# A change to a kernel

A Trainium2 kernel in raw Bass. Each change is traced through the code before it is run; then its result is given, and at the end why.

## The inputs

From the reference program:

~~~python
D_MODEL = 1024
BATCH = 1
SEQ = 4096
DEPTH = 1
DEC_BATCH = 8
DEC_SEQ = 16
PAST_LEN = 1024
CHUNK = 64
PLE_DIM = 256
H_A = 8
DK = 64
DV = 64
W_A = H_A * DV
QKV_A = 2 * H_A * DK + H_A * DV
CONV_W = 4
H_B = 8
D_B = 64
W_B = H_B * D_B
LEFT_CHUNKS = 8
BAND_PAST = LEFT_CHUNKS * CHUNK
MAX_REL = 128
N_REL = 2 * MAX_REL + 1
D_MIX = W_A + W_B
SPLIT_SIZES = (QKV_A, H_A, H_A, W_A, W_B, W_B, W_B, W_B)
D_PROJ = sum(SPLIT_SIZES)
EPS = 1e-6
kernel_name = 'hybrid_gdn_chunkband_streaming_step'
_drawn_inputs = setup_inputs
def setup_inputs(seed: int = 0) -> dict:
    key = jax.random.key(seed)
    ks = jax.random.split(key, 24)
    f32 = jnp.float32
    def nrm(k, shape, s):
        return jax.random.normal(k, shape, f32) * s
    wc = min(BAND_PAST, PAST_LEN)
    dt = jnp.exp(jax.random.uniform(ks[12], (DEPTH, H_A), f32, math.log(1e-3), math.log(1e-1)))
    return {
        'x_prompt': nrm(ks[0], (BATCH, SEQ, D_MODEL), 1.0),
        'x_sample': nrm(ks[1], (DEC_BATCH, DEC_SEQ, D_MODEL), 1.0),
        'state_conv': nrm(ks[2], (DEPTH, DEC_BATCH, CONV_W - 1, QKV_A), 1.0),
        'state_gdn': nrm(ks[3], (DEPTH, DEC_BATCH, H_A, DK, DV), 0.3),
        'cache_k': nrm(ks[4], (DEPTH, DEC_BATCH, wc, H_B, D_B), 1.0),
        'cache_v': nrm(ks[5], (DEPTH, DEC_BATCH, wc, H_B, D_B), 1.0),
        'p_prompt': nrm(ks[6], (DEPTH, BATCH, SEQ, PLE_DIM), 1.0),
        'p_sample': nrm(ks[7], (DEPTH, DEC_BATCH, DEC_SEQ, PLE_DIM), 1.0),
        'ln_g': 1.0 + nrm(ks[8], (DEPTH, D_MODEL), 0.05),
        'w_in': nrm(ks[9], (DEPTH, D_MODEL, D_PROJ), D_MODEL ** -0.5),
        'conv_w': nrm(ks[10], (DEPTH, CONV_W, QKV_A), CONV_W ** -0.5),
        'a_log': jnp.log(jax.random.uniform(ks[11], (DEPTH, H_A), f32, 1.0, 16.0)),
        'dt_bias': dt + jnp.log(-jnp.expm1(-dt)),
        'gdn_norm_g': 1.0 + nrm(ks[13], (DEPTH, DV), 0.05),
        'q_norm_g': 1.0 + nrm(ks[14], (DEPTH, D_B), 0.05),
        'k_norm_g': 1.0 + nrm(ks[15], (DEPTH, D_B), 0.05),
        'rel_bias': nrm(ks[16], (DEPTH, H_B, N_REL), 0.5),
        'w_out': nrm(ks[17], (DEPTH, D_MIX, D_MODEL), D_MIX ** -0.5),
        'w_ple_proj': nrm(ks[18], (DEPTH, PLE_DIM, D_MODEL), PLE_DIM ** -0.5),
        'ple_norm_g': 1.0 + nrm(ks[19], (DEPTH, D_MODEL), 0.05),
        'w_ple_gate': nrm(ks[20], (DEPTH, D_MODEL, D_MODEL), D_MODEL ** -0.5),
    }
def setup_inputs(seed=0):
    import zlib
    import numpy as np
    out = dict(_drawn_inputs(seed))
    spreads = {}
    factors = {'cache_k': 2.782,
     'gdn_norm_g': 3.034,
     'q_norm_g': 8.0,
     'rel_bias': 5.279,
     'ple_norm_g': 3.501}
    for name, (base, spread) in spreads.items():
        noise = np.random.default_rng([zlib.crc32(name.encode()), seed]).standard_normal(out[name].shape)
        drawn = base * np.exp(spread * noise) if base else spread * noise
        out[name] = jnp.asarray(drawn.astype(out[name].dtype))
    for name, factor in factors.items():
        out[name] = (out[name] * factor).astype(out[name].dtype)
    return out
~~~

## The kernel

This version passes the check below. Parts that the changes do not touch are left out, as marked.

~~~python
from contextlib import ExitStack
import concourse.bass as bass
import numpy as np
from concourse import mybir
F32 = mybir.dt.float32
F32R = mybir.dt.float32r
ACT = mybir.ActivationFunctionType
ALU = mybir.AluOpType
AX = mybir.AxisListType
P = 128
EPS = 1e-6
class Phase:
# ... lines 13 to 15 left out
    def sb(self, name, shape, dt=F32):
        return self.stack.enter_context(self.nc.sbuf_tensor(name, shape, dt))
    def ps(self, name, shape, dt=F32):
        return self.stack.enter_context(self.nc.psum_tensor(name, shape, dt))
    def sem(self, name):
        self.sems.append(self.nc.alloc_semaphore(name=name))
        return self.sems[-1]
# ... lines 23 to 28 left out
    for sem, value in regs:
# ... lines 30 to 43 left out
def load_weight(sp, k, stages, rows, there, lo_ok):
    if k >= len(stages):
        sp.wait_ge(lo_ok, k - len(stages) + 1)
    sp.dma_start(stages[k % len(stages)], rows).then_inc(there[k], 16)
def weight_hi(e, k, stages, hi, there, hi_ok):
    e.wait_ge(there[k], 16)
    e.activation(hi[k], stages[k % len(stages)], ACT.Copy).then_inc(hi_ok, 1)
def weight_lo(v, k, stages, hi, lo, hi_ok, lo_ok):
    v.wait_ge(hi_ok, k + 1)
    v.tensor_tensor(lo[k], stages[k % len(stages)], hi[k].bitcast(F32), ALU.subtract).then_inc(lo_ok, 1)
def slot(n):
    return n // 32 * 32 + n % 2 * 16 + n % 32 // 2
def project_a(nc, d, s):
    D, KT, QKV = s.D, s.D // P, s.QKV
    TILES = s.SEQ // P + 1
    BLOCKS = s.SEQ // (2 * P)
    G = QKV // P
    HA, N, HALO, TAPS = s.HA, 2 * P, s.CONVW - 1, s.CONVW
    C = s.DV
    PARTS, PCOLS, ROWS_S = 4, 32, 3
    MIDDLE = BLOCKS // 2
    SAMPLE = 2 * MIDDLE + 2
# ... lines 66 to 72 stand in the diff
    HALVES = len(PIECES) // 2
    with ExitStack() as stack:
        ph = Phase(nc, stack)
        w_hi = ph.sb("a_w_hi", [P, KT, QKV], F32R)
# ... lines 77 to 83 stand in the diff
        raw_s = [ph.sb(f"a_raw_s{i}", [P, P]) for i in range(ROWS_S)]
        raw = [ph.sb(f"a_raw{i}", [P, HALO + N]) for i in range(RING)]
        halo = ph.sb("a_halo", [P, G, HALO])
        act = [ph.sb(f"a_act{i}", [P, G, N]) for i in range(2)]
        kq = [ph.sb(f"a_kq{i}", [P, 512]) for i in range(2)]
        qsq = ph.sb("a_qsq", [P, PAIRS, N])
        ssq_rows = ph.sb("a_ssq_rows", [P, N])
        pair_ones = ph.sb("a_pair_ones", [P, 32])
        taps = ph.sb("a_taps", [P, TAPS, G])
        w_ab = ph.sb("a_w_ab", [P, KT, PCOLS])
        lnT = ph.sb("a_lnT", [P, KT])
        ident = ph.sb("a_ident", [P, P])
        ssq = ph.sb("a_ssq", [P, 2])
        var = ph.sb("a_var", [P, 2])
        rstd = ph.sb("a_rstd", [P, 2])
# ... lines 99 to 102 left out
        gate = ph.sb("a_gate", [2 * HA, N])
        gate_s = ph.sb("a_gate_s", [2 * HA, N])
        xa, na, u, en, ln_w, sp_, gc, beta = (ph.sb(f"a_{k}", [2 * HA, N]) for k in (
# ... lines 106 to 112 stand in the diff
        ln_in = ph.sem("a_ln_in")
        w_ab_in = ph.sem("a_w_ab_in")
# ... lines 115 to 119 left out
        rated = ph.sem("a_rated")
        w_in = [ph.sem(f"a_w_in{i}") for i in range(SLOTS)]
        w_hi_ok = ph.sem("a_w_hi_ok")
        w_lo_v = ph.sem("a_w_lo_v")
        w_lo_g = ph.sem("a_w_lo_g")
        x_in = [ph.sem(f"a_x_in{i}") for i in range(2)]
# ... lines 126 to 133 stand in the diff
        grp_ok = ph.sem("a_grp_ok")
        evac = ph.sem("a_evac")
# ... lines 136 to 144 left out
        rows_ok = ph.sem("a_rows_ok")
        rows_out = ph.sem("a_rows_out")
# ... lines 147 to 153 stand in the diff
        V_AB, S_AB = 10 + PARTS, 3
        stage = [act[1][:, :, :].rearrange("p g n -> p (g n)")[:, i * WIDEST:(i + 1) * WIDEST] for i in range(SLOTS)]
# ... lines 156 to 166 left out
        def sets_tiles(q):
            return [SAMPLE] if sets[q] is None else [t for t in tiles_of(sets[q]) if t != SAMPLE]
# ... lines 169 to 175 left out
        product_at = {(0, 2): [0, 1], (MIDDLE, 8): [SAMPLE]}
        for b in range(1, BLOCKS):
            for x, t in enumerate(t for t in tiles_of(b) if t != SAMPLE):
# ... lines 179 to 185 left out
        def lo_part(eng, m, done):
            k, a, b = PIECES[m]
            eng.wait_ge(w_hi_ok, m + 1)
            eng.tensor_tensor(w_lo[:, k, a:b], stage[m % SLOTS][:, 0:b - a], w_hi[:, k, a:b].bitcast(F32),
                              ALU.subtract).then_inc(done, 1)
        block = stack.enter_context(nc.Block())
        @block.sync
# ... lines 193 to 204 stand in the diff
                e = f % 2
                for c2 in range(2):
# ... lines 207 to 209 left out
            def store_rows(b):
                sp.wait_ge(rows_ok, b + 1)
                for p in range(PAIRS):
                    sp.dma_start(d.ssqT[p::PAIRS, b * N:(b + 1) * N], ssq_rows[32 * p:32 * p + 2, :])\
# ... lines 214 to 220 left out
            def store_gates(q):
                sp.wait_ge(ab_v, V_AB * (q + 1))
                b, n, ok = sets[q], N // C, ab_stored
# ... lines 224 to 227 left out
                for x, there in ((gc[0:HA, :], d.gcC), (beta[HA:2 * HA, :], d.betaC)):
                    for e in range(2):
# ... lines 230 to 238 stand in the diff
                sp.dma_start(stage[m % SLOTS][:, 0:b - a], d.w_in[k * P:(k + 1) * P, a:b]).then_inc(w_in[m % SLOTS], 16)
                if m == 12:
                    sp.dma_start(w_ab[:, :, :], d.w_in[:, QKV:QKV + PCOLS].rearrange("(k p) c -> p k c", p=P)).then_inc(w_ab_in, 16)
                if m == 5:
                    with nc.allow_non_contiguous_dma(reason="small per-channel constants, once"):
                        for j in range(TAPS):
                            sp.dma_start(taps[:, j, :], d.conv_w[j, :].rearrange("(g p) -> p g", p=P)).then_inc(consts, 16)
                        sp.wait_ge(cleared, 2)
                        sp.dma_start(dt_b[0:HA, :], d.dt_bias.rearrange("(h o) -> h o", o=1)).then_inc(consts, 16)
                        sp.dma_start(alog[0:HA, :], d.a_log.rearrange("(h o) -> h o", o=1)).then_inc(consts, 16)
                if m == 16:
                    load_x(2)
                    spill(0)
# ... lines 252 to 257 stand in the diff
                        store_kq(b - 1, f)
                        if b == MIDDLE:
                            store_s(f)
# ... lines 261 to 266 stand in the diff
                            store_s(g)
                    if b and x == 1:
# ... lines 269 to 278 left out
            with nc.allow_non_contiguous_dma(reason="three columns, once"):
                sp.wait_ge(halo_ok, G * BLOCKS)
                sp.dma_start(d.lastT.rearrange("(g p) t -> p g t", p=P), halo[:, :, :]).then_inc(last_rows, 16)
# ... lines 282 to 288 stand in the diff
            for i in range(ROWS_S):
                sp.wait_ge(rows_s[i], 16 * (G // ROWS_S))
        @block.gpsimd
        def _(pool):
            identity(pool, ident, filled)
# ... lines 294 to 301 left out
            def norm(t):
                a = t % 2
                pool.wait_ge(ssq_ok, t + 1)
# ... lines 305 to 310 stand in the diff
                if n >= RING:
                    pool.wait_ge(conv, TAPS * (n - RING + 1))
# ... lines 313 to 317 left out
                pool.tensor_copy(halo[:, g, :], x[:, N:]).then_inc(halo_ok, 1)
            def query_squares(b):
                x = act[b % 2][:, 0:PAIRS, :]
                pool.wait_ge(silu, G * b + PAIRS)
# ... lines 322 to 328 stand in the diff
            for b in range(BLOCKS):
                ahead = list(tiles_of(b + 1))
                for g in range(G):
                    halos(b, g)
                    if b == 0 and g < HALVES // 2:
# ... lines 334 to 343 stand in the diff
        def _(e):
            def square(t):
                e.wait_ge(x_in[t % 2], 16 * (t // 2 + 1))
# ... lines 347 to 361 stand in the diff
                e.activation(w_hi[:, k, a:b], stage[m % SLOTS][:, 0:b - a], ACT.Copy).then_inc(w_hi_ok, 1)
# ... lines 363 to 365 left out
            def take_kq(b, f):
# ... lines 367 to 370 left out
                e.activation(kq[f % 2][:, :], psK[:, :], ACT.Copy).then_inc(kq_ok, 1)
            def take_rows(b):
                e.wait_ge(rows_ps, b + 1)
                if b:
                    e.wait_ge(rows_out, 16 * PAIRS * b)
# ... lines 376 to 385 stand in the diff
                    split_hi(0)
# ... lines 387 to 390 left out
            def gates(kind, q):
                at, n = V_AB * q + PARTS, N if sets[q] is not None else P
                if kind == "exp":
                    e.wait_ge(ab_v, at + 2)
                    e.activation(u[:, :], na[:, :], ACT.Exp).then_inc(ab_s, 1)
                    e.activation(en[:, :], xa[:, :], ACT.Exp, scale=-1.0).then_inc(ab_s, 1)
# ... lines 397 to 399 left out
            for b in range(BLOCKS):
                ahead = list(tiles_of(b + 1))
                for g in range(G):
                    n = G * b + g
                    e.wait_ge(grp_ok, n + 1)
                    if b == MIDDLE:
                        if g >= ROWS_S:
                            e.wait_ge(rows_s[g % ROWS_S], 16 * (g // ROWS_S))
                        e.activation(raw_s[g % ROWS_S][:, :], psG[g % 4][:, N:N + P], ACT.Copy).then_inc(evac_s, 1)
                    if n >= RING:
                        e.wait_ge(conv, TAPS * (n - RING + 1))
                        e.wait_ge(halo_ok, n - RING + 1)
                    e.activation(raw[n % RING][:, HALO:], psG[g % 4][:, 0:N], ACT.Copy).then_inc(evac, 1)
# ... lines 413 to 420 left out
                        take_rows(b - 1)
# ... lines 422 to 443 stand in the diff
                        gates(*step)
# ... lines 445 to 447 left out
            take_rows(BLOCKS - 1)
# ... lines 449 to 461 stand in the diff
                        weights_ready(pe, first + k + 1)
                    last = matmul3(nc, out, w_hi[:, k, cols], w_lo[:, k, cols], xT_hi[b % 2][:, k, 0:n],
                                   xT_lo[b % 2][:, k, 0:n], k == 0, k == KT - 1)
                return last
            def gate_product(t):
                b, a = place(t)
                q = sets.index(None) if t == SAMPLE else sets.index(b)
                at = slice(0, P) if t == SAMPLE else slice(a * P, (a + 1) * P)
                pe.wait_ge(full_ok, t + 1)
# ... lines 471 to 474 left out
                if b >= 2:
# ... lines 476 to 482 stand in the diff
                a, x = f // 2, act[b % 2]
# ... lines 484 to 494 left out
            def query_sums(b):
                pe.wait_ge(qsq_ok, b + 1)
                q = sets.index(min(b + 1, BLOCKS - 1))
                pe.wait_ge(ab_v, V_AB * q + PARTS)
# ... lines 499 to 506 stand in the diff
                pe.wait_ge(lo_ok, own[-1] + 1)
                for g in range(G):
# ... lines 509 to 516 left out
                    if b and g < 4:
                        keys_queries(b - 1, g)
# ... lines 519 to 529 stand in the diff
                keys_queries(BLOCKS - 1, f)
            query_sums(BLOCKS - 1)
        @block.vector
        def _(v):
# ... lines 534 to 536 left out
            v.memset(gate_s[:, :], 1.0).then_inc(cleared, 1)
            v.wait_ge(cleared, 4)
# ... lines 539 to 557 stand in the diff
                x = raw[n % RING]
                v.wait_ge(evac, n + 1)
# ... lines 560 to 566 left out
                v.tensor_scalar(out, x[:, 0:N], taps[:, 0, g:g + 1], None, ALU.mult).then_inc(conv, 1)
                for j in range(1, TAPS):
                    v.wait_ge(conv, done + j)
                    v.scalar_tensor_tensor(out, x[:, j:j + N], taps[:, j, g:g + 1], out, ALU.mult, ALU.add).then_inc(conv, 1)
            def gates(kind, q):
                at = V_AB * q + PARTS - 1
                n, sample = (P, True) if sets[q] is None else (N, False)
                if kind == "sum":
                    v.wait_ge(ab_ok, ab_done(q))
# ... lines 576 to 578 left out
                    v.tensor_scalar(xa[:, 0:n], psAB[0:2 * HA, 0:n], dt_b[:, :], None, ALU.add).then_inc(ab_v, 1)
                    for x in range(1, PARTS):
                        v.wait_ge(ab_v, V_AB * q + x)
                        v.tensor_tensor(xa[:, 0:n], xa[:, 0:n], psAB[PCOLS * x:PCOLS * x + 2 * HA, 0:n], ALU.add).then_inc(ab_v, 1)
# ... lines 583 to 657 left out
    v, g, e, sp = [], [], [], []
# ... lines 659 to 721 left out
    when, at, left = {}, {k: 0 for k in lists}, {k: 0.0 for k in lists}
# ... lines 723 to 739 left out
def project_b(nc, d, s):
    D, KT = s.D, s.D // P
    TILES = s.SEQ // P + 1
# ... lines 743 to 746 left out
    C, HA = s.DV, s.HA
    CHUNKS = (TILES - 1) * P // C
    CC = CHUNKS // GROUPS
    LEAD, XBUFS, BANKS, STAGES, PRE, FILL, LAG = 2, 2, 5, 2, 4, 6, 3
# ... lines 751 to 777 left out
    with ExitStack() as stack:
        ph = Phase(nc, stack)
# ... lines 780 to 782 left out
        x_full = [ph.sb(f"b_x_full{i}", [P, KT, P]) for i in range(2)]
        xT_hi = [ph.sb(f"b_xT_hi{i}", [P, KT, P], F32R) for i in range(XBUFS)]
        xT_lo = [ph.sb(f"b_xT_lo{i}", [P, KT, P], F32R) for i in range(XBUFS)]
        ROWS = 3
        rows = [ph.sb(f"b_rows{i}", [P, W]) for i in range(ROWS)]
# ... lines 788 to 813 left out
        x_in = [ph.sem(f"b_x_in{i}") for i in range(XBUFS)]
        hi_ok = ph.sem("b_hi_ok")
        lo_ok = ph.sem("b_lo_ok")
# ... lines 817 to 823 left out
        gained = ph.sem("b_gained")
# ... lines 825 to 863 left out
        def recurrence(eng, counter, tmp, n, j, first, last, made, col=None):
            N, U = matrices(n)
# ... lines 866 to 868 left out
            if col is not None:
                if j == 1 or j % COPIED == 0:
                    block = slice(j // COPIED * COPIED, (j // COPIED + 1) * COPIED)
                    eng.tensor_copy(col[:, :, :], N[:, :, block].rearrange("p i j -> p j i")).then_inc(counter, 1)
# ... lines 873 to 876 left out
            for x, (c0, c1) in enumerate(parts):
# ... lines 878 to 882 left out
                eng.tensor_tensor(t, U[:, c0:c1, j:j + 1].to_broadcast([P, c1 - c0, L]),
                                  factor.unsqueeze(1).to_broadcast([P, c1 - c0, L]), ALU.mult).then_inc(counter, 1)
# ... lines 885 to 895 left out
        def _(sp):
            def load_x(n):
                if n >= 2:
                    sp.wait_ge(lo_ok, n - 1)
                sp.dma_start(x_full[n % 2][:, :, :], d.xT[visits[n][0]]).then_inc(x_in[n % 2], 16)
# ... lines 901 to 907 left out
            def store(u):
                n, seg = units[u]
                if u in gains:
                    sp.wait_ge(gained, gains.index(u) + 1)
# ... lines 912 to 918 left out
            def solve(u):
                for step in plan["sp"].get(u, ()):
# ... lines 921 to 954 left out
                    else:
                        sp.wait_ge(v_beta, n + 1)
                        sp.wait_ge(g_beta, 2 * (n + 1))
                        U = matrices(n)[1]
# ... lines 959 to 993 left out
        def _(pool):
# ... lines 995 to 999 left out
            def solve(u):
                for step in plan["g"].get(u, ()):
                    kind, n, x = (step + (0, 0))[:3]
                    N, U = matrices(n)
# ... lines 1004 to 1026 left out
                    else:
                        rows_x = slice(C // 2 + 16 * x, C // 2 + 16 * (x + 1))
                        pool.wait_ge(g_rec, rec_total(C // 2, C, n))
                        pool.tensor_tensor(U[:, rows_x, :], U[:, rows_x, :],
                                           betal[:, n, rows_x].unsqueeze(2).to_broadcast([P, 16, C]), ALU.mult).then_inc(g_beta, 1)
            for u in range(-PRE, 0):
                solve(u)
            def rstd(i):
# ... lines 1035 to 1041 left out
            def gain(u):
# ... lines 1043 to 1045 left out
                pool.tensor_tensor(out, out, norm_g[:, g:g + 1, :].to_broadcast([P, H, DB]), ALU.mult).then_inc(gained, 1)
# ... lines 1047 to 1055 left out
        def _(e):
            def weight(seg, k):
# ... lines 1058 to 1061 left out
                e.activation(w_hi[SLOT[seg]][:, k, :], there, ACT.Copy).then_inc(w_hi_ok, 1)
            def split_hi(n):
                e.wait_ge(x_in[n % 2], 16 * (n // 2 + 1))
                if n >= XBUFS:
                    e.wait_ge(prod, ends[n - XBUFS] + 1)
                e.activation(xT_hi[n % XBUFS][:, :, :], x_full[n % 2][:, :, :], ACT.Copy).then_inc(hi_ok, 1)
            def solve(u):
                for step in plan["e"].get(u, ()):
# ... lines 1070 to 1081 left out
                    else:
                        N, U = matrices(n)
# ... lines 1084 to 1089 left out
                        e.activation(U[:, part, :], N[:, :, part].rearrange("p i c -> p c i"), ACT.Copy).then_inc(s_ut, 1)
                        if x == 3:
                            e.wait_ge(filled, 2)
                            e.wait_ge(s_ut, 5 * n + 4)
                            e.activation(U[:, :, :].rearrange("p a b -> p (a b)")[:, ::C + 1], ones[:, :], ACT.Copy).then_inc(s_ut, 1)
# ... lines 1095 to 1102 left out
            for u, (n, seg) in enumerate(units):
# ... lines 1104 to 1106 left out
                if u < HEADS:
                    if u:
                        e.wait_ge(ms_ok, u)
                    e.activation(head_sq[:, :], psP[u % BANKS][:, :], ACT.Square).then_inc(sq_ok, 1)
# ... lines 1111 to 1137 left out
        def _(v):
# ... lines 1139 to 1147 left out
            def solve(u):
                for step in plan["v"].get(u, ()):
                    kind, n, x = (step + (0, 0))[:3]
                    N, U = matrices(n)
# ... lines 1152 to 1200 left out
            def scaled(i):
# ... lines 1202 to 1226 left out
M_NEG, M_NEG_S, M_EYE, M_BASE, M_LEVEL, M_OWN = 0, 1, 2, 3, 4, 10
# ... lines 1228 to 1249 left out
def delta(nc, d, s):
# ... lines 1251 to 1258 left out
    with ExitStack() as stack:
        ph = Phase(nc, stack)
        def some(name, shape, n=BUFS):
            return [ph.sb(f"d_{name}{i}", shape) for i in range(n)]
        ident = ph.sb("d_ident", [P, P])
# ... lines 1264 to 1270 left out
        rows = ph.sb("d_rows", [3 * H, s.SEQ])
# ... lines 1272 to 1290 left out
        psB = ph.ps("d_psB", [P, W])
# ... lines 1292 to 1397 left out
        def _(g):
# ... lines 1399 to 1406 left out
            def scaled(t):
# ... lines 1408 to 1632 left out
def delta_sample(nc, d, s, cache):
# ... lines 1634 to 1638 left out
    G, TAPS, HALO = s.QKV // P, s.CONVW, s.CONVW - 1
    R = NS * HALO
    BANK = 512
    RQ = 2 * TS
# ... lines 1643 to 1663 left out
    with ExitStack() as stack:
        ph = Phase(nc, stack)
        masks = ph.sb("e_masks", [P, M_OWN + 1, P])
        ident = ph.sb("e_ident", [P, P])
# ... lines 1668 to 1685 left out
        ssq, var, rn = (ph.sb(f"e_{k}", [P, 2 * H]) for k in ("ssq", "var", "rn"))
# ... lines 1687 to 1690 left out
        KT = ph.sb("e_KT", [P, PAIRS, P])
# ... lines 1692 to 1694 left out
        T, P1 = dd, base
# ... lines 1696 to 1701 left out
        ps = [ph.ps(f"e_ps{i}", [P, BANK]) for i in range(8)]
# ... lines 1703 to 1797 left out
        def _(pe):
            pe.wait_ge(raw_in, 16 * RAW)
            for_g(pe, "ident")
            def transposes(bank, src):
                for p in range(PAIRS):
                    last = nc.tensor.transpose(ps[bank][:, p * P:(p + 1) * P], src(p), ident[:, :])
                last.then_inc(t_ok, 1)
# ... lines 1805 to 1870 left out
            for h in range(H):
                for q, bank in enumerate((2, 3, 5, 6)):
                    rows = slice(q * RQ, (q + 1) * RQ)
# ... lines 1874 to 2041 left out
def attend(nc, d, s):
# ... lines 2043 to 2051 left out
    with ExitStack() as stack:
        ph = Phase(nc, stack)
        KT = ph.sb("f_KT", [P, PAIRS, s.SEQ])
# ... lines 2055 to 2070 left out
        ident = ph.sb("f_ident", [P, P])
# ... lines 2072 to 2157 left out
        def _(e):
            def probabilities(a, h):
# ... lines 2160 to 2165 left out
                e.activation(prob[h % 4][:, 0:n], neg[h % 2][:, 0:n], ACT.Exp, scale=-1.0, bias=low[a.b][:, h:h + 1],
                             accum_out=total[a.b][:, h:h + 1]).then_inc(prob_ok, 1)
# ... lines 2168 to 2208 left out
        def _(pe):
# ... lines 2210 to 2227 left out
            def scores(a, pair):
# ... lines 2229 to 2233 left out
                for at in range(0, n * P, CHUNK):
                    end = min(at + CHUNK, n * P)
                    for e in range(2):
                        rows = slice(e * C, (e + 1) * C)
# ... lines 2238 to 2368 left out
class SampleCache:
    BUFS = 3
    def __init__(self, nc, stack, s):
        W, KT = s.HB * s.DB, s.BAND // P
        def sb(name, shape):
            return stack.enter_context(nc.sbuf_tensor(name, shape, F32))
        self.rows = sb("g_rows", [P, 2 * W])
# ... lines 2376 to 2388 left out
    def load_first(self, sp, d, s):
        W, C, TS = s.HB * s.DB, s.DB, s.DECT
        fresh = slice(s.SEQ, s.SEQ + P)
        sp.dma_start(self.rows[:, :], d.rows_b[fresh, W:3 * W]).then_inc(self.rows_in, 16)
# ... lines 2393 to 2398 left out
def attend_sample(nc, d, s, cache):
# ... lines 2400 to 2403 left out
    KT, KEYS = s.BAND // P, s.BAND + TS
# ... lines 2405 to 2410 left out
    with ExitStack() as stack:
        ph = Phase(nc, stack)
        ph.sems += cache.sems
        rows, zb, k, v_ = cache.rows, cache.zb, cache.k, cache.v
# ... lines 2415 to 2429 left out
        ident, anti = ph.sb("g_ident", [P, P]), ph.sb("g_anti", [P, P])
# ... lines 2431 to 2449 left out
        def _(sp):
# ... lines 2451 to 2454 left out
            with nc.allow_non_contiguous_dma(reason="a mask of eight columns, once"):
                sp.dma_start(heads[:, :], d.masks[:, M_OWN, 0:H]).then_inc(consts, 16)
# ... lines 2457 to 2475 left out
        def _(e):
            def copies(b):
                for i in range(PAIRS // 2):
# ... lines 2479 to 2481 left out
                    e.activation(kT[b % 2][:, 2 * i, 0:s.BAND], ps_k[0][:, :], ACT.Copy).then_inc(kT_even, 1)
# ... lines 2483 to 2503 left out
        def _(pe):
# ... lines 2505 to 2536 left out
            def turn_prob(b):
# ... lines 2538 to 2543 left out
                nc.tensor.transpose(turn[0:TS, KT * P:(KT + 1) * P], prob[:, KT * P:], ident[:, :]).then_inc(turn_ps, 1)
# ... lines 2545 to 2570 left out
        def _(v):
# ... lines 2572 to 2586 left out
            v.tensor_copy(bias[:, 0:far], bias[:, far:far + 1].to_broadcast([P, far])).then_inc(start_ok, 1)
# ... lines 2588 to 2635 left out
def combine(nc, d, s):
    D, KT = s.D, s.D // P
# ... lines 2638 to 2640 left out
    TILES = s.SEQ // P + 1
# ... lines 2642 to 2646 left out
    with ExitStack() as stack:
        ph = Phase(nc, stack)
# ... lines 2649 to 2664 left out
        squares = ph.sb("h_squares", [P, D], mybir.dt.bfloat16)
        ssq, var, rstd, exponent = (ph.sb(f"h_{k}", [P, 1]) for k in ("ssq", "var", "rstd", "exponent"))
        ident = ph.sb("h_ident", [P, P])
        psT = ph.ps("h_psT", [P, D])
# ... lines 2669 to 2677 left out
        x_in = ph.sem("h_x_in")
# ... lines 2679 to 2706 left out
        def rows(prompt, sample, a):
# ... lines 2708 to 2712 left out
        def _(sp):
# ... lines 2714 to 2716 left out
            def load_x(a):
                sp.dma_start(x[:, :], rows(d.x_p, d.x_s, a)).then_inc(x_in, 16)
            def load_p(a):
                sp.dma_start(p_in_rows[a.b][:, :], rows(d.p_p, d.p_s, a)).then_inc(p_in[a.b], 16)
# ... lines 2721 to 2733 left out
            def iteration(a):
# ... lines 2735 to 2743 left out
                sp.dma_start(rows(d.y_p, d.y_s, a), y[a.b][:, :]).then_inc(stored[a.b], 16)
            pipeline(sp, iteration)
            for b in range(2):
                sp.wait_ge(stored[b], 16 * (1 + (TILES + 1 - b) // 2))
        @block.gpsimd
        def _(g):
# ... lines 2750 to 2752 left out
            def iteration(a):
                waits_apart(g, (filled, 3), [(e_sq, a.t + 1)])
                g.tensor_scalar(var[:, :], ssq[:, :], 1.0 / D, EPS, ALU.mult, ALU.add).then_inc(e_var, 1)
                g.wait_ge(e_var, a.t + 1)
                g.tensor_tensor(rstd[:, :], var[:, :], exponent[:, :], ALU.pow).then_inc(e_rstd, 1)
            pipeline(g, iteration)
        @block.scalar
        def _(sc):
            def split_weight(k):
                weight_hi(sc, k, stages, parts_hi, w_in, w_hi_ok)
            def split_m(a):
                sc.wait_ge(mT_ps, a.t + 1)
                sc.activation(mT_hi[:, :, :], psT[:, :].rearrange("p (k n) -> p k n", k=MT), ACT.Copy).then_inc(m_hi, 1)
# ... lines 2766 to 2771 left out
            def iteration(a):
                sc.wait_ge(hT_ps, a.t + 1)
                sc.activation(hT_hi[:, :, :], psT[:, :].rearrange("p (k n) -> p k n", k=KT), ACT.Copy).then_inc(h_hi, 1)
                sc.wait_ge(pT_ps, a.t + 1)
                sc.activation(pT_hi[:, :, :], psE[:, 0:s.PLE].rearrange("p (k n) -> p k n", k=PT), ACT.Copy).then_inc(p_hi, 1)
# ... lines 2777 to 2781 left out
                sc.activation(squares[:, :], psE[:, :], ACT.Square, accum_out=ssq[:, :]).then_inc(e_sq, 1)
# ... lines 2783 to 2844 left out
        def _(v):
# ... lines 2846 to 2856 left out
            def split_m(a):
                low(mT_lo, mT_hi, psT[:, :], m_hi, m_lo, a)
            def residual(a):
                v.wait_ge(x_in, 16 * (a.t + 1))
# ... lines 2861 to 2872 left out
            def iteration(a):
                low(hT_lo, hT_hi, psT[:, :], h_hi, h_lo, a)
# ... lines 2875 to 2882 left out
                for n in range(HALVES):
                    v.scalar_tensor_tensor(e[:, half(n)], psE[:, half(n)], rstd[:, :], gain[:, half(n)], ALU.mult, ALU.mult)\
# ... lines 2885 to 2894 left out
class Dram:
# ... lines 2896 to 2906 stand in the diff
    d.gdn_g, d.q_g, d.k_g, d.rel = gdn_norm_g[0], q_norm_g[0], k_norm_g[0], rel_bias[0]
    d.w_out, d.w_ple, d.ple_g, d.w_gate = w_out[0], w_ple_proj[0], ple_norm_g[0], w_ple_gate[0]
    (y_p, y_s, conv_p, gdn_p, k_p, v_p, conv_s, gdn_s, k_s, v_s) = outs
    d.y_p, d.y_s = y_p[0], y_s.rearrange("b t c -> (b t) c")
    d.conv_p, d.conv_s = conv_p[0, 0], conv_s[0].rearrange("b t c -> (b t) c")
    d.gdn_p, d.gdn_s = gdn_p[0, 0], gdn_s[0]
    d.k_p, d.v_p = k_p[0, 0].rearrange("t h c -> t (h c)"), v_p[0, 0].rearrange("t h c -> t (h c)")
    d.k_s, d.v_s = k_s[0].rearrange("b t h c -> (b t) (h c)"), v_s[0].rearrange("b t h c -> (b t) (h c)")
    def scratch(name, shape):
        return nc.dram_tensor(name, shape, F32, kind="Internal").ap()
    T = s.SEQ + P
    d.gcT = scratch("gcT", [s.HA, T])
    d.betaT = scratch("betaT", [s.HA, T])
    NCH, NT = s.SEQ // s.DV, s.SEQ // P
    d.qkvB = scratch("qkvB", [NT // 2, P, s.QKV // P, 2 * P])
    d.kq = scratch("kq", [NCH, s.HA, 2, s.DV, s.DV])
    d.UQ = scratch("UQ", [2, s.DV, NT, s.HA, 2, s.DV])
    d.gcC, d.betaC, d.ketr = (scratch(k, [NCH, s.HA, s.DV]) for k in ("gcC", "betaC", "ketr"))
    d.krow, d.qrow = (scratch(k, [NCH, s.HA, s.DV]) for k in ("krow", "qrow"))
    d.gt = scratch("gt", [NCH, s.HA])
    d.ssqT = scratch("ssqT", [s.HA, s.SEQ])
    d.lastT = scratch("lastT", [s.QKV, s.CONVW - 1])
    d.rawT_s = scratch("rawT_s", [s.QKV, P])
    d.mixed = scratch("mixed", [T, 2 * s.HB * s.DB])
    d.xT = scratch("xT", [T // P + 1, P, s.D // P, P])
    d.masks = masks
    s.EXT = 3 * P
    d.rel_ext = scratch("rel_ext", [s.HB, s.EXT])
    d.rows_b = scratch("rows_b", [T, 5 * s.HB * s.DB])
    project_a(nc, d, s)
    project_b(nc, d, s)
    delta(nc, d, s)
    with ExitStack() as stack:
        cache = SampleCache(nc, stack, s)
        delta_sample(nc, d, s, cache)
# ... lines 2942 to 2947 stand in the diff
    s.DECB, s.DECT, _ = inputs["x_sample"].shape
    _, s.CONVW, s.QKV = inputs["conv_w"].shape
    s.HA = inputs["a_log"].shape[1]
    _, s.HB, s.NREL = inputs["rel_bias"].shape
    _, _, s.BAND, _, s.DB = inputs["cache_k"].shape
    s.PLE = inputs["p_prompt"].shape[-1]
    s.DV = inputs["gdn_norm_g"].shape[1]
    return s
INPUTS = ("x_prompt", "x_sample", "state_conv", "state_gdn", "cache_k", "cache_v", "p_prompt", "p_sample", "ln_g", "w_in",
          "conv_w", "a_log", "dt_bias", "gdn_norm_g", "q_norm_g", "k_norm_g", "rel_bias", "w_out", "w_ple_proj",
          "ple_norm_g", "w_ple_gate")
def kernel(**inputs):
    import concourse.bacc as bacc
    from concourse.bass_utils import run_bass_kernel_spmd
    s = sizes(inputs)
    keep = min(s.BAND, s.SEQ)
    outputs = [(1, s.SEQ, s.D), (s.DECB, s.DECT, s.D), (1, 1, s.CONVW - 1, s.QKV), (1, 1, s.HA, s.DV, s.DV),
               (1, 1, keep, s.HB, s.DB), (1, 1, keep, s.HB, s.DB), (1, s.DECB, s.CONVW - 1, s.QKV),
               (1, s.DECB, s.HA, s.DV, s.DV), (1, s.DECB, s.DECT, s.HB, s.DB), (1, s.DECB, s.DECT, s.HB, s.DB)]
    nc = bacc.Bacc("TRN2", target_bir_lowering=False, num_devices=1)
    arrays = {f"in_{name}": np.ascontiguousarray(inputs[name]) for name in INPUTS}
# ... lines 2969 to 2974 stand in the diff
~~~

## The check

Each version is built for the chip and then run in the instruction-level simulator with its race detector on. The run must end, and the outputs must be finite and agree with the reference within bounds. A version can fail by a data race, a semaphore race, a deadlock, NaN or inf, wrong values, a read of memory that it has not written, or a refusal by the build. The simulator fills memory that was never written with NaN and refuses most reads of bytes that still belong to an earlier tile.

## Change 1, to the kernel above

~~~diff
--- before.py
+++ after.py
@@ -66,7 +66,7 @@
     order = list(range(SAMPLE)) + [TILES - 1] + list(range(SAMPLE, TILES - 1))
     sets = list(range(MIDDLE + 1)) + [None] + list(range(MIDDLE + 1, BLOCKS))
     PAIRS = HA // 2
-    RING, SLOTS = 6, 7
+    RING, SLOTS, XBUFS = 6, 7, 2
     CUTS = [0, 3 * P, 6 * P, 9 * P, QKV]
     PIECES = [(k, CUTS[i], CUTS[i + 1]) for i in range(4) for k in range(KT)]
     WIDEST = max(b - a for k, a, b in PIECES)
@@ -77,7 +77,7 @@
         w_lo = ph.sb("a_w_lo", [P, KT, QKV], F32R)
         x_raw = [ph.sb(f"a_x{i}", [P, D]) for i in range(2)]
         squares = ph.sb("a_squares", [P, D], mybir.dt.bfloat16)
-        x_full = [ph.sb(f"a_x_full{i}", [P, KT, P]) for i in range(2)]
+        x_full = [ph.sb(f"a_x_full{i}", [P, KT, P]) for i in range(XBUFS)]
         room = [N + P if b == MIDDLE % 2 else N for b in range(2)]
         xT_hi = [ph.sb(f"a_xT_hi{i}", [P, KT, room[i]], F32R) for i in range(2)]
         xT_lo = [ph.sb(f"a_xT_lo{i}", [P, KT, room[i]], F32R) for i in range(2)]
@@ -106,7 +106,7 @@
             "xa", "na", "u", "en", "ln_w", "softplus", "gc", "beta"))
         w, c = na, u
         nx, rx, g_, bden = sp_, c, ln_w, w
-        psT = ph.ps("a_psT", [P, KT * P])
+        psB = ph.ps("a_psB", [P, 512])
         psG = [ph.ps(f"a_psG{i}", [P, 512]) for i in range(4)]
         psAB = ph.ps("a_psAB", [P, 512])
         psK = ph.ps("a_psK", [P, 512])
@@ -126,8 +126,9 @@
         ssq_ok = ph.sem("a_ssq_ok")
         var_ok = ph.sem("a_var_ok")
         rstd_ok = ph.sem("a_rstd_ok")
-        scaled = ph.sem("a_scaled")
-        xT_ps = ph.sem("a_xT_ps")
+        xT_in = [ph.sem(f"a_xT_in{i}") for i in range(XBUFS)]
+        gained = ph.sem("a_gained")
+        rstd_ps = ph.sem("a_rstd_ps")
         full_ok = ph.sem("a_full_ok")
         hi_ok = ph.sem("a_hi_ok")
         lo_ok = ph.sem("a_lo_ok")
@@ -147,7 +148,7 @@
         ab_ok = ph.sem("a_ab_ok")
         ab_v = ph.sem("a_ab_v")
         ab_s = ph.sem("a_ab_s")
-        spilled = [ph.sem(f"a_spilled{i}") for i in range(2)]
+        spilled = [ph.sem(f"a_spilled{i}") for i in range(XBUFS)]
         stored = [ph.sem(f"a_stored{i}") for i in range(2)]
         ab_stored = ph.sem("a_ab_stored")
         last_rows = ph.sem("a_last_rows")
@@ -193,12 +194,19 @@
         def _(sp):
             def load_x(t):
                 if t >= 2:
-                    sp.wait_ge(xT_ps, t - 1)
+                    sp.wait_ge(ssq_ok, t - 1)
                 src = d.x_p[order[t] * P:(order[t] + 1) * P, :] if t != SAMPLE else d.x_s
                 sp.dma_start(x_raw[t % 2][:, :], src).then_inc(x_in[t % 2], 16)
+            def load_xT(t):
+                if t >= XBUFS:
+                    sp.wait_ge(spilled[t % XBUFS], 16 * (t // XBUFS))
+                    sp.wait_ge(lo_ok, t - XBUFS + 1)
+                    sp.wait_ge(ab_ok, t - XBUFS + 1)
+                src = d.xT_p[order[t] * P:(order[t] + 1) * P, :] if t != SAMPLE else d.xT_s
+                sp.dma_start(x_full[t % XBUFS][:, :, :], src.rearrange("p (k n) -> p k n", k=KT)).then_inc(xT_in[t % XBUFS], 16)
             def spill(t):
                 sp.wait_ge(full_ok, t + 1)
-                sp.dma_start(d.xT[order[t]], x_full[t % 2][:, :, :]).then_inc(spilled[t % 2], 16)
+                sp.dma_start(d.xT[order[t]], x_full[t % XBUFS][:, :, :]).then_inc(spilled[t % XBUFS], 16)
             def store_kq(b, f):
                 n = 4 * b + f
                 sp.wait_ge(kq_ok, n + 1)
@@ -230,9 +238,11 @@
                         sp.dma_start(there[n * b:n * (b + 1), e * PAIRS:(e + 1) * PAIRS].rearrange("n h i -> h n i"),
                                      x[e::2, :].rearrange("h (n i) -> h n i", n=n)).then_inc(ok, 16)
             load_x(0)
+            load_xT(0)
             with nc.allow_non_contiguous_dma(reason="small per-channel constants, once"):
                 sp.dma_start(lnT[:, :], d.ln_g.rearrange("(k p) -> p k", p=P)).then_inc(ln_in, 16)
             load_x(1)
+            load_xT(1)
             for m, (k, a, b) in enumerate(PIECES):
                 if m >= SLOTS:
                     weights_ready(sp, m - SLOTS + 1)
@@ -252,6 +262,7 @@
                 if m == 20:
                     load_x(3)
                     spill(1)
+            load_xT(2)
             for b in range(BLOCKS):
                 if b:
                     for f in range(4):
@@ -261,6 +272,8 @@
                 for x, t in enumerate(tiles_of(b + 1)):
                     if t + 2 < TILES:
                         load_x(t + 2)
+                    if t + 1 < TILES:
+                        load_xT(t + 1)
                     spill(t)
                     if b == MIDDLE:
                         for g in (range(4, 8), range(8, G))[x]:
@@ -282,7 +295,8 @@
             for i in range(2):
                 sp.wait_ge(stored[i], 16 * (BLOCKS // 2))
                 sp.wait_ge(kq_out[i], 32 * 2 * BLOCKS)
-                sp.wait_ge(spilled[i], 16 * ((TILES + 1 - i) // 2))
+            for i in range(XBUFS):
+                sp.wait_ge(spilled[i], 16 * ((TILES + XBUFS - 1 - i) // XBUFS))
             sp.wait_ge(rows_out, 16 * PAIRS * BLOCKS)
             sp.wait_ge(ab_stored, stores_of(len(sets)))
             sp.wait_ge(last_rows, 16)
@@ -305,6 +319,11 @@
                 pool.tensor_scalar(var[:, a:a + 1], ssq[:, a:a + 1], 1.0 / D, EPS, ALU.mult, ALU.add).then_inc(var_ok, 1)
                 pool.wait_ge(var_ok, t + 1)
                 pool.tensor_tensor(rstd[:, a:a + 1], var[:, a:a + 1], neg_half[:, a:a + 1], ALU.pow).then_inc(rstd_ok, 1)
+            def channel_gain(t):
+                x = x_full[t % XBUFS]
+                pool.wait_ge(xT_in[t % XBUFS], 16 * (t // XBUFS + 1))
+                pool.tensor_tensor(x[:, :, :], x[:, :, :], lnT[:, :].unsqueeze(2).to_broadcast([P, KT, P]), ALU.mult)\
+                    .then_inc(gained, 1)
             def halos(b, g):
                 n = G * b + g
                 x = raw[n % RING]
@@ -322,7 +341,10 @@
                 if b:
                     pool.wait_ge(rows_ps, b)
                 pool.tensor_tensor(qsq[:, :, :], x, x, ALU.mult).then_inc(qsq_ok, 1)
+            pool.wait_ge(ln_in, 16)
+            channel_gain(0)
             norm(0)
+            channel_gain(1)
             norm(1)
             for i in range(HALVES // 2):
                 lo_part(pool, 2 * i + 1, w_lo_g)
@@ -334,10 +356,13 @@
                         lo_part(pool, HALVES + 2 * g + 1, w_lo_g)
                     if g == 0 and ahead:
                         norm(ahead[0])
+                        channel_gain(ahead[0])
                     if g == 5 and len(ahead) > 1:
                         norm(ahead[1])
+                        channel_gain(ahead[1])
                     if g == 8 and len(ahead) > 2:
                         norm(ahead[2])
+                        channel_gain(ahead[2])
                     if g == 8:
                         query_squares(b)
         @block.scalar
@@ -347,15 +372,12 @@
                 if t:
                     e.wait_ge(ssq_ok, t)
                 e.activation(squares[:, :], x_raw[t % 2][:, :], ACT.Square, accum_out=ssq[:, t % 2:t % 2 + 1]).then_inc(ssq_ok, 1)
-            def scale(t):
-                e.wait_ge(rstd_ok, t + 1)
-                e.activation(x_raw[t % 2][:, :], x_raw[t % 2][:, :], ACT.Copy, scale=rstd[:, t % 2:t % 2 + 1]).then_inc(scaled, 1)
             def split_hi(t):
                 b, a = place(t)
                 e.wait_ge(full_ok, t + 1)
                 if b >= 2:
                     e.wait_ge(grp_ok, G * (b - 1))
-                e.activation(xT_hi[b % 2][:, :, a * P:(a + 1) * P], x_full[t % 2][:, :, :], ACT.Copy).then_inc(hi_ok, 1)
+                e.activation(xT_hi[b % 2][:, :, a * P:(a + 1) * P], x_full[t % XBUFS][:, :, :], ACT.Copy).then_inc(hi_ok, 1)
             def hi_part(m):
                 k, a, b = PIECES[m]
                 e.wait_ge(w_in[m % SLOTS], 16 * (m // SLOTS + 1))
@@ -376,10 +398,8 @@
                 e.activation(ssq_rows[:, :], psAB[:, N:], ACT.Copy).then_inc(rows_ok, 1)
             square(0)
             square(1)
-            scale(0)
             hi_part(0)
             hi_part(1)
-            scale(1)
             for m in range(2, HALVES):
                 hi_part(m)
                 if m == 4:
@@ -422,22 +442,16 @@
                     if ahead:
                         if g == 0:
                             square(ahead[0])
-                        if g == 1:
-                            scale(ahead[0])
                         if g == 4:
                             split_hi(ahead[0])
                     if len(ahead) > 1:
                         if g == 5:
                             square(ahead[1])
-                        if g == 6:
-                            scale(ahead[1])
                         if g == 9:
                             split_hi(ahead[1])
                     if len(ahead) > 2:
                         if g == 7:
                             square(ahead[2])
-                        if g == 9:
-                            scale(ahead[2])
                         if g == 11:
                             split_hi(ahead[2])
                     for step in gate_steps[b, g]:
@@ -449,13 +463,12 @@
         @block.tensor
         def _(pe):
             pe.wait_ge(filled, 7)
-            def transposes(t):
-                pe.wait_ge(scaled, t + 1)
+            def spread(t):
+                a = t % 2
+                pe.wait_ge(rstd_ok, t + 1)
                 if t:
                     pe.wait_ge(full_ok, t)
-                for k in range(KT):
-                    last = nc.tensor.transpose(psT[:, k * P:(k + 1) * P], x_raw[t % 2][:, k * P:(k + 1) * P], ident[:, :])
-                last.then_inc(xT_ps, 1)
+                nc.tensor.transpose(psB[:, 0:P], rstd[:, a:a + 1].to_broadcast([P, P]), ident[:, :]).then_inc(rstd_ps, 1)
             def product(out, cols, b, n, first):
                 for k in range(KT):
                     if first is not None:
@@ -476,7 +489,7 @@
                     pe.wait_ge(rows_ok, b if t == SAMPLE else b - 1)
                 for k0 in range(0, KT, PARTS):
                     for x in range(PARTS):
-                        last = nc.tensor.matmul(psAB[PCOLS * x:PCOLS * (x + 1), at], w_ab[:, k0 + x, :], x_full[t % 2][:, k0 + x, :],
+                        last = nc.tensor.matmul(psAB[PCOLS * x:PCOLS * (x + 1), at], w_ab[:, k0 + x, :], x_full[t % XBUFS][:, k0 + x, :],
                                                 start=k0 == 0, stop=k0 + PARTS == KT)
                 last.then_inc(ab_ok, 1)
             def keys_queries(b, f):
@@ -499,8 +512,8 @@
                 for p in range(PAIRS):
                     last = nc.tensor.matmul(psAB[32 * p:32 * (p + 1), N:], pair_ones[:, :], qsq[:, p, :], start=True, stop=True)
                 last.then_inc(rows_ps, 1)
-            transposes(0)
-            transposes(1)
+            spread(0)
+            spread(1)
             for b in range(BLOCKS):
                 own, ahead = tiles_of(b), list(tiles_of(b + 1))
                 n = P * len(own)
@@ -519,11 +532,11 @@
                     if b and g == 7:
                         query_sums(b - 1)
                     if g == 3 and ahead:
-                        transposes(ahead[0])
+                        spread(ahead[0])
                     if g == 8 and len(ahead) > 1:
-                        transposes(ahead[1])
+                        spread(ahead[1])
                     if g == 10 and len(ahead) > 2:
-                        transposes(ahead[2])
+                        spread(ahead[2])
                     for t in product_at.get((b, g), ()):
                         gate_product(t)
             for f in range(4):
@@ -539,19 +552,16 @@
             v.memset(gate[:, 0:N:C], 0.0).then_inc(cleared, 1)
             v.memset(gate_s[:, 0:N:s.DECT], 0.0).then_inc(cleared, 1)
             v.wait_ge(cleared, 6)
-            v.wait_ge(ln_in, 16)
             def full(t):
-                v.wait_ge(xT_ps, t + 1)
-                if t >= 2:
-                    v.wait_ge(spilled[t % 2], 16 * (t // 2))
-                    v.wait_ge(lo_ok, t - 1)
-                    v.wait_ge(ab_ok, t - 1)
-                v.tensor_tensor(x_full[t % 2][:, :, :], psT[:, :].rearrange("p (k n) -> p k n", k=KT),
-                                lnT[:, :].unsqueeze(2).to_broadcast([P, KT, P]), ALU.mult).then_inc(full_ok, 1)
+                x = x_full[t % XBUFS]
+                v.wait_ge(gained, t + 1)
+                v.wait_ge(rstd_ps, t + 1)
+                v.tensor_tensor(x[:, :, :], x[:, :, :], psB[:, 0:P].unsqueeze(1).to_broadcast([P, KT, P]), ALU.mult)\
+                    .then_inc(full_ok, 1)
             def split_lo(t):
                 b, a = place(t)
                 v.wait_ge(hi_ok, t + 1)
-                v.tensor_tensor(xT_lo[b % 2][:, :, a * P:(a + 1) * P], x_full[t % 2][:, :, :],
+                v.tensor_tensor(xT_lo[b % 2][:, :, a * P:(a + 1) * P], x_full[t % XBUFS][:, :, :],
                                 xT_hi[b % 2][:, :, a * P:(a + 1) * P].bitcast(F32), ALU.subtract).then_inc(lo_ok, 1)
             def convolve(b, g):
                 n = G * b + g
@@ -2896,11 +2906,12 @@
     pass
 class Sizes:
     pass
-def build(nc, args, outs, s, masks):
+def build(nc, args, outs, s, masks, columns):
     d = Dram()
     (x_prompt, x_sample, state_conv, state_gdn, cache_k, cache_v, p_prompt, p_sample, ln_g, w_in, conv_w, a_log,
      dt_bias, gdn_norm_g, q_norm_g, k_norm_g, rel_bias, w_out, w_ple_proj, ple_norm_g, w_ple_gate) = args
     d.x_p, d.x_s = x_prompt[0], x_sample.rearrange("b t c -> (b t) c")
+    d.xT_p, d.xT_s = columns["xT_p"], columns["xT_s"]
     d.ln_g, d.w_in, d.conv_w, d.a_log, d.dt_bias = ln_g[0], w_in[0], conv_w[0], a_log[0], dt_bias[0]
     d.state_conv, d.state_gdn, d.cache_k, d.cache_v = state_conv[0], state_gdn[0], cache_k[0], cache_v[0]
     d.p_p, d.p_s = p_prompt[0, 0], p_sample[0].rearrange("b t c -> (b t) c")
@@ -2942,6 +2953,15 @@
         attend_sample(nc, d, s, cache)
     attend(nc, d, s)
     combine(nc, d, s)
+def columns_first(rows):
+    T, N = rows.shape
+    tiles = np.reshape(rows, (T // P, P, N // P, P))
+    return np.ascontiguousarray(np.transpose(tiles, (0, 3, 2, 1)).reshape(T, N))
+def laid_out(inputs, s):
+    out = {}
+    out["xT_p"] = columns_first(inputs["x_prompt"][0])
+    out["xT_s"] = columns_first(np.reshape(inputs["x_sample"], (s.DECB * s.DECT, s.D)))
+    return out
 def sizes(inputs):
     s = Sizes()
     _, s.SEQ, s.D = inputs["x_prompt"].shape
@@ -2969,6 +2989,9 @@
     arrays["in_masks"] = delta_masks(s.DECT)
     args = [nc.dram_tensor(name, a.shape, F32, kind="ExternalInput").ap() for name, a in arrays.items()]
     outs = [nc.dram_tensor(f"out_{i}", shape, F32, kind="ExternalOutput").ap() for i, shape in enumerate(outputs)]
-    build(nc, args[:-1], outs, s, args[-1])
+    laid = laid_out(inputs, s)
+    columns = {name: nc.dram_tensor(f"in_{name}", a.shape, F32, kind="ExternalInput").ap() for name, a in laid.items()}
+    arrays.update({f"in_{name}": a for name, a in laid.items()})
+    build(nc, args[:len(INPUTS)], outs, s, args[-1], columns)
     r = run_bass_kernel_spmd(nc, [arrays], core_ids=[0])
     return tuple(r.results[0][f"out_{i}"] for i in range(len(outputs)))
~~~

### Trace

1. Hunks in diff order.
- `XBUFS = 2` is added; `x_full` and `spilled` now have `XBUFS` entries, so sizes are unchanged.
- `psT` (two banks) goes; `psB` (one bank) comes.
- Semaphores `scaled` and `xT_ps` go; `xT_in[2]`, `gained` and `rstd_ps` come.
- Sync: `load_x` waits on `ssq_ok`; `load_xT` is new, called for 0 and 1 at the start, for 2 after the weight loop, then for `t + 1` per tile; final `spilled` waits are regrouped.
- Pool: `channel_gain` multiplies `x_full` in place by `lnT`, after each `norm`, both in the prologue and in the block loop.
- Scalar: `scale` and its calls go; `x_full` is indexed by `XBUFS`.
- Tensor: `spread` replaces `transposes`, writing `psB[:, 0:P]`.
- Vector: `full` multiplies `x_full` in place by `psB`; its `spilled`, `lo_ok`, `ab_ok` and `ln_in` waits go.
- Host: `columns_first`, `laid_out`, `columns`, `d.xT_p`, `d.xT_s`.

2. PSUM. Seven banks are now named: `psB`, four `psG`, `psAB`, `psK`, against eight before. `a_psB` does not reuse a name in this function. SBUF sizes are the same. Space closes.

3. Layout. `columns_first` reshapes to (tile, n, k, p) and transposes by (0, 3, 2, 1) to (tile, p, k, n), then back to [T, N]. The DMA view `"p (k n) -> p k n"` of 128 rows therefore gives x[n, k*128+p] at [p, k, n], which is what the old transposes made. The arrays are created as `in_xT_p` and `in_xT_s` and filled in `arrays` before the run. `args[:len(INPUTS)]` and `args[-1]` still give the 21 inputs and the masks, because `args` is formed before `arrays.update`.

4. `spread`. The input is `rstd[:, a:a + 1].to_broadcast([P, P])`, so in[p, j] = rstd[p] and the transpose gives psB[j, p] = rstd[p]. Multiplying [p, k, n] by psB[p, n] scales column n by its token's rstd, as needed. The output is fp32 within one bank, and the vector instruction has one PSUM input and one SBUF input, which the Trainium skill's PSUM page allows. `spread(t)` waits for `full_ok` at t, so `full(t-1)` has left `psB`.

5. Can `norm(t+2)` overwrite `rstd[:, t % 2]` while `spread(t)` still reads it, now that `load_x` waits only on `ssq_ok`? `norm(t+2)` waits for `ssq_ok` at t+3, raised by `square(t+2)` on the scalar engine. With ahead = [2, 3] in block 0 and [4, 5] in block 1, `square(4)` comes after `split_hi(2)` at g = 4, and that waits for `full_ok` 3; `full(2)` waits for `rstd_ps` 3. In the block with three ahead tiles, `square(ahead[2])` at g = 7 follows `split_hi(ahead[0])` at g = 4. That wait closes the order, for `ssq` too. `x_raw` is read only by `square`, so `ssq_ok >= t - 1` covers `load_x(t)`.

6. `x_full` reuse. `load_xT(t)` waits for `spilled` of t-2, for `lo_ok` t-1 and for `ab_ok` t-1. For t = 2 that is `spilled[0] >= 16`, `lo_ok >= 1`, `ab_ok >= 1`. `split_hi(t-2)` is covered through `split_lo`, which waits for `hi_ok`. The readers are covered. `channel_gain` then waits for the DMA and `full` waits for `gained`. The data order closes.

7. Where does each wait stand on its queue? Pool first, in block 0. The prologue does `channel_gain(0)`, `norm(0)`, `channel_gain(1)`, `norm(1)`, then `lo_part` for i in 0..7, pieces 1, 3, ..., 15 (`HALVES` = 32 // 2 = 16, since KT = 8 and there are four cuts). The `xT_in` waits there are `[0] >= 16` and `[1] >= 16`, met by `load_xT(0)` and `load_xT(1)` before the weight loop. The prologue closes.

8. Pool, b = 0, g = 0: `halos(0, 0)`, then `lo_part(pool, 17, w_lo_g)`, then `norm(2)`, then `channel_gain(2)`. That last one runs `pool.wait_ge(xT_in[0], 16 * (2 // 2 + 1))`, so `xT_in[0] >= 32`. Only the second load into buffer 0, `load_xT(2)`, brings the value from 16 to 32. Pool pieces done by then: 8 + 1 = 9, the last being 17. Piece 19 is `HALVES + 2*1 + 1`, done at g = 1, behind this wait on the same queue.

9. Sync: where is `load_xT(2)`? The line stands after the `if m == 20:` block, at the indentation of `for b in range(BLOCKS):`, so it is issued only once all 32 weight pieces have been issued. Each piece with m >= `SLOTS` = 7 first runs `weights_ready(sp, m - SLOTS + 1)`. Hand run:
- m = 7: n = 1, piece 0 must be done.
- m = 16: n = 10, pieces 0 to 9. `load_x(2)` and `spill(0)` follow.
- m = 25: n = 19, pieces 0 to 18; the pool's last is 17, available.
- m = 26: n = 20, pieces 0 to 19; piece 19 is the pool's tenth.

The body of `weights_ready` is left out. The need is however visible: piece 26 goes to `stage[26 % 7]` = `stage[5]`, and piece 19 used `stage[19 % 7]` = `stage[5]`, which `lo_part(19)` on the pool still has to read. A load there needs that reader done, and the count `m - SLOTS + 1` = 20 names exactly that.

10. Does the cycle have a way out? Pool waits at `channel_gain(2)` for `load_xT(2)`. Sync cannot reach `load_xT(2)` before m = 26, which waits for the pool's piece 19. Pool cannot reach piece 19 before `channel_gain(2)` ends. A queue's later instruction cannot pass an earlier unmet wait. No third queue raises `xT_in` or `w_lo_g`, since `lo_part` with `w_lo_g` is called only from the pool code shown. Is `ahead` empty in block 0? With 16 blocks and MIDDLE = 8, tiles 0 and 1 are block 0's own, so `ahead` starts at tile 2, and `if g == 0 and ahead` holds. The earlier code had only `norm(2)` there, fed by `load_x(2)` at m = 16, so no such cycle existed.

11. Remaining places. `load_xT(2)` would also wait for `ab_ok >= 1`, the gate product at (0, 2), a further dependency, but the cycle in step 10 comes first. Final waits: `spilled[0] >= 16 * ((33+1)//2)` = 272 and `spilled[1] >= 256`, which match 17 and 16 tiles. Those close.

12. Weighing. The arithmetic, layout and buffer reuse hold. The fault is the ordering of `load_xT(2)` behind the weight loop against `channel_gain(2)` ahead of the pool's remaining `lo_part` calls, and it does not depend on timing. The forecast is a deadlock in block 0, with sync stopped at piece 26 and the pool at `xT_in[0] >= 32`. The one reservation is the unseen body of `weights_ready`.

Verdict before the run: it deadlocks (chance of passing: 4 in 100).

### Result

The version deadlocked.

~~~text
DeadlockException: Deadlock detected!
simulate(): machine quiescent with 24 timeline(s) still parked — deadlock:
  core 0 I-10127: parked on SemWait { wait: SyncWait { sync_type: semaphore, id: 134, ant_name: Some("a_halo_in"), wait_mode: sem_ge_imm, wait_value: Some(2), wait_reg: None }, receive_overhead_ns: 7 }
  core 0 I-134: parked on SemWait { wait: SyncWait { sync_type: semaphore, id: 118, ant_name: Some("a_w_lo_v"), wait_mode: sem_ge_imm, wait_value: Some(10), wait_reg: None }, receive_overhead_ns: 0 }
  core 0 I-2316: parked on SemWait { wait: SyncWait { sync_type: semaphore, id: 136, ant_name: Some("a_conv"), wait_mode: sem_ge_imm, wait_value: Some(8), wait_reg: None }, receive_overhead_ns: 8 }
[cut]
~~~

## Trying a fix

Steps 8 to 10 found it: `channel_gain(2)` blocks `halos(0, 1)` (`a_halo_in` 2), hence likely the vector's piece 18 (`a_w_lo_v` 10), stopping sync at piece 25, not 26. With two buffers `load_xT(20)` repeats it behind the sample's gate product; a third removes both, paid for by one `x_raw`.

~~~diff
--- before.py
+++ after.py
@@ -67,5 +67,5 @@
     sets = list(range(MIDDLE + 1)) + [None] + list(range(MIDDLE + 1, BLOCKS))
     PAIRS = HA // 2
-    RING, SLOTS, XBUFS = 6, 7, 2
+    RING, SLOTS, XBUFS = 6, 7, 3
     CUTS = [0, 3 * P, 6 * P, 9 * P, QKV]
     PIECES = [(k, CUTS[i], CUTS[i + 1]) for i in range(4) for k in range(KT)]
@@ -76,5 +76,5 @@
         w_hi = ph.sb("a_w_hi", [P, KT, QKV], F32R)
         w_lo = ph.sb("a_w_lo", [P, KT, QKV], F32R)
-        x_raw = [ph.sb(f"a_x{i}", [P, D]) for i in range(2)]
+        x_raw = [ph.sb("a_x0", [P, D])] * 2
         squares = ph.sb("a_squares", [P, D], mybir.dt.bfloat16)
         x_full = [ph.sb(f"a_x_full{i}", [P, KT, P]) for i in range(XBUFS)]
@@ -194,6 +194,6 @@
         def _(sp):
             def load_x(t):
-                if t >= 2:
-                    sp.wait_ge(ssq_ok, t - 1)
+                if t:
+                    sp.wait_ge(ssq_ok, t)
                 src = d.x_p[order[t] * P:(order[t] + 1) * P, :] if t != SAMPLE else d.x_s
                 sp.dma_start(x_raw[t % 2][:, :], src).then_inc(x_in[t % 2], 16)
@@ -244,4 +244,5 @@
             load_x(1)
             load_xT(1)
+            load_xT(2)
             for m, (k, a, b) in enumerate(PIECES):
                 if m >= SLOTS:
@@ -261,7 +262,5 @@
                     spill(0)
                 if m == 20:
-                    load_x(3)
                     spill(1)
-            load_xT(2)
             for b in range(BLOCKS):
                 if b:
@@ -271,7 +270,6 @@
                             store_s(f)
                 for x, t in enumerate(tiles_of(b + 1)):
-                    if t + 2 < TILES:
-                        load_x(t + 2)
                     if t + 1 < TILES:
+                        load_x(t + 1)
                         load_xT(t + 1)
                     spill(t)
~~~

`load_xT(2)` now needs no wait and precedes the weights, and `load_xT(20)` needs tile 17's product instead of the sample's. One 4 KiB buffer replaces another, so the SBUF total stands; two semaphores are added. `load_x(t)` now waits for `square(t - 1)`, so tile 3's rows arrive after the weight loop. The left-out places of `take_kq`, `full` and the later gate products remain the main risk of another cycle. Chance of passing: 77 in 100.

The patched version passed the check.

The pass confirms that this patch ends the block 0 deadlock; the patched version was not run on a chip. It cures the fault and keeps the change, but gives up the second `x_raw`: `load_x(t)` now waits for `square(t - 1)`, so that load no longer overlaps that square. The repeat at `load_xT(20)` guessed at left-out lines, and neither the third buffer nor the earlier call ran alone. The third buffer by itself does not remove the block 0 cycle: with `load_xT(2)` still behind the weight loop, `channel_gain(2)` would wait for it as before. The earlier call ends that cycle, and the buffer lets the call go without a wait.

## Why change 1 failed

The rule comes from the code: a queue cannot pass its own unmet wait, so a wait may stand ahead of work only if its supply does not depend on that work.

Before the change Pool had only `norm(2)` there, fed by `load_x(2)` at m = 16, and the waits for reuse of `x_full` stood on Vector, in `full`.

A chip would hang too: the hang-debugging page lists an unsatisfiable set of semaphore waits as a cause.

The trace in hindsight. Steps 8 to 10 decided it: the two ends, `channel_gain(2)` and the late `load_xT(2)`, are right. Step 9 stopped short at m = 25 with "the pool's last is 17, available": among pieces 0 to 18, piece 18 is also needed, and it is Vector's. So step 12's "sync stopped at piece 26" is likely one piece late. The edge through Pool's piece 19 is also a cycle, though likely not the one reached. Steps 9, 10 and 12 rested on the unseen `weights_ready`; step 12 names that reservation. Step 1 is wrong where it puts `channel_gain` after each `norm` in the prologue: there `channel_gain` comes first, as step 7 has it. The verdict does not turn on this.

To carry over. When a load is added behind a loop of loads on one queue, and its consumer is put ahead of work on another engine, follow each loop wait through every engine that feeds it, including halos passed between Pool and Vector, and ask whether the consumer stands ahead of that work.
